# A change to a kernel

A Trainium2 kernel in raw Bass. Each change is traced through the code before it is run; then its result is given, and at the end why.

## The inputs

From the reference program:

~~~python
D_MODEL = 1024
BATCH = 1
SEQ = 256
DEPTH = 2
MOBA_HEADS = 8
MOBA_HEAD_DIM = D_MODEL // 16
MOBA_WIDTH = MOBA_HEADS * MOBA_HEAD_DIM
MOBA_BLOCK = 256
MOBA_TOPK = 3
MOBA_Q_CHUNK = 64
ROPE_THETA = 10000.0
GLA_HEADS = 4
GLA_DK = D_MODEL // 16
GLA_DV = D_MODEL // 8
GLA_KW = GLA_HEADS * GLA_DK
GLA_VW = GLA_HEADS * GLA_DV
GLA_RANK = 16
GLA_TEMP = 16.0
GLA_CHUNK = 64
CONV_CH = D_MODEL // 2
CONV_WIDTH = 31
D_FF = 4 * D_MODEL
N_BRANCH = 3
EPS = 1e-6
NEG = -1e30
IN_SIZES = (MOBA_WIDTH, MOBA_WIDTH, MOBA_WIDTH,
            GLA_KW, GLA_KW, GLA_VW, GLA_RANK, GLA_VW,
            CONV_CH, CONV_CH,
            N_BRANCH * D_MODEL)
IN_WIDTH = sum(IN_SIZES)
kernel_name = 'hybrid_moba_gla_conformer_gated'
_drawn_inputs = setup_inputs
def setup_inputs(seed: int = 0) -> dict:
    key = jax.random.key(seed)
    ks = jax.random.split(key, 24)
    f32 = jnp.float32
    def nrm(k, shape, fan_in):
        return jax.random.normal(k, shape, f32) * (fan_in ** -0.5)
    def gain(k, shape):
        return 1.0 + 0.02 * jax.random.normal(k, shape, f32)
    def bias(k, shape, s):
        return s * jax.random.normal(k, shape, f32)
    L = DEPTH
    return {
        'x': jax.random.normal(ks[0], (BATCH, SEQ, D_MODEL), f32),
        'positions': jnp.broadcast_to(jnp.arange(SEQ, dtype=jnp.int32), (BATCH, SEQ)),
        'g_mix_pre': gain(ks[1], (L, D_MODEL)),
        'w_in': nrm(ks[2], (L, D_MODEL, IN_WIDTH), D_MODEL),
        'b_gate': bias(ks[3], (L, N_BRANCH * D_MODEL), 0.1),
        'w_gla_a2': nrm(ks[4], (L, GLA_RANK, GLA_KW), GLA_RANK),
        'b_gla_a': bias(ks[5], (L, GLA_KW), 0.1),
        'g_gla_norm': gain(ks[6], (L, GLA_DV)),
        'w_dw': nrm(ks[7], (L, CONV_WIDTH, CONV_CH), CONV_WIDTH),
        'b_dw': bias(ks[8], (L, CONV_CH), 0.02),
        'g_conv_ln': gain(ks[9], (L, CONV_CH)),
        'b_conv_ln': bias(ks[10], (L, CONV_CH), 0.02),
        'w_moba_o': nrm(ks[11], (L, MOBA_WIDTH, D_MODEL), MOBA_WIDTH),
        'w_gla_o': nrm(ks[12], (L, GLA_VW, D_MODEL), GLA_VW),
        'w_conv_o': nrm(ks[13], (L, CONV_CH, D_MODEL), CONV_CH),
        'w_mix_out': nrm(ks[14], (L, D_MODEL, D_MODEL), D_MODEL),
        'g_mix_post': gain(ks[15], (L, D_MODEL)),
        'g_mlp_pre': gain(ks[16], (L, D_MODEL)),
        'w_mlp_up': nrm(ks[17], (L, D_MODEL, D_FF), D_MODEL),
        'w_mlp_down': nrm(ks[18], (L, D_FF, D_MODEL), D_FF),
        'g_mlp_post': gain(ks[19], (L, D_MODEL)),
    }
def setup_inputs(seed=0):
    import zlib
    import numpy as np
    out = dict(_drawn_inputs(seed))
    spreads = {}
    factors = {'g_gla_norm': 14.829,
     'g_conv_ln': 12.802,
     'b_conv_ln': 13.503,
     'g_mlp_pre': 3.018,
     'g_mlp_post': 3.361,
     'g_mix_post': 2.84}
    for name, (base, spread) in spreads.items():
        noise = np.random.default_rng([zlib.crc32(name.encode()), seed]).standard_normal(out[name].shape)
        drawn = base * np.exp(spread * noise) if base else spread * noise
        out[name] = __import__('jax').numpy.asarray(drawn.astype(out[name].dtype))
    for name, factor in factors.items():
        out[name] = (out[name] * factor).astype(out[name].dtype)
    return out
~~~

## The kernel

This version passes the check below. Parts that the changes do not touch are left out, as marked.

~~~python
from contextlib import ExitStack
import concourse.bass as bass
from concourse import mybir
F32 = mybir.dt.float32
F32R = mybir.dt.float32r
I32 = mybir.dt.int32
ACT = mybir.ActivationFunctionType
ALU = mybir.AluOpType
AX = mybir.AxisListType
P = 128
D = 1024
S = 256
T = S // P
DEPTH = 2
KC = D // P
EPS = 1e-6
NEG = -1e30
HEADS = 8
DH = 64
PAIRS = HEADS // 2
GH = 4
GDK = 64
GDV = 128
RANK = 16
CHUNK = 64
CH = 512
CC = CH // P
TAPS = 31
FF = 4096
HALF = DH // 2
COLS = 512
# ... lines 32 to 44 left out
GROUPS = (
# ... lines 46 to 56 left out
STRIPS = []
# ... lines 58 to 63 left out
LAST_STRIP = {g: u for u, (g, j, first, last) in enumerate(STRIPS) if last}
assert NS % RAW_SLOTS == 0 and NS % SPLIT_SLOTS == 0 and len(GROUPS) % 2 == 0
LEVELS = [0, 32, 16, 8, 4, 2, 1]
JOBS_OF = {
# ... lines 68 to 74 left out
for _i in range(len(LEVELS)):
    JOBS_OF[f"level{_i}"] = [f"lev{_i}_{hh}" for hh in range(2)]
for _i in range(3):
    JOBS_OF[f"state{_i}"] = [f"st{_i}"]
for _i in range(PAIRS):
# ... lines 80 to 82 left out
for _i in range(8):
    JOBS_OF[f"hid_turn{_i}"] = [f"h0_{_i}", f"h1_{_i}"]
AFTER = {}
def place(u, *steps):
    AFTER.setdefault(u, []).extend(steps)
# ... lines 88 to 96 left out
for _i in range(1, len(LEVELS) + 1):
    _u = 12 + 2 * _i
# ... lines 99 to 110 left out
place(28, ("use", "kd_turn"))
place(29, "k_turn", "state0")
place(30, ("use", "k_turn"), ("use", "state0"), "state1")
place(31, ("use", "state1"), "state2")
# ... lines 115 to 144 stand in the diff
    for u in range(FIRST_TAP, LAST_TAP + 1):
        g, _, _, last = STRIPS[u]
        steps = [s if isinstance(s, str) else s[1] for s in AFTER.get(u, []) if s not in JOBS_OF]
        load[u] = SPLIT_COST + sum(COST.get(s.rstrip("0123456789"), 0.0) for s in steps)
# ... lines 149 to 151 left out
    while True:
# ... lines 153 to 159 left out
        if tap == TAPS:
            return spots
# ... lines 162 to 177 stand in the diff
    by_tile[LAST_STRIP["w21"] - 3] = "w20"
    by_tile[NS - 4] = "dn0"
    spots = tap_spots()
    def rest(u):
        steps = []
# ... lines 183 to 186 left out
        g, _, _, last = STRIPS[u]
        if last and g not in ("w20", "w21", "mo0", "mo1", "dn0", "dn1"):
            steps.append(("evac", (g, tuple(range(T)))))
        return steps + AFTER.get(u, []) + [("tap", k) for k in spots.get(u, [])]
    plan = []
    for u in range(SPLIT_SLOTS):
        plan += [("hi", u)] + ([("lo", u)] if u < SPLIT_SLOTS - 1 else [])
        if u == 0:
            plan += ["pre_turn0", ("use", "pre_turn0")]
    u = 0
# ... lines 197 to 205 stand in the diff
            plan += [("mm", (u, 0)), ("mm", (u, 1))] + rest(u)
            u += 1
    return plan
# ... lines 209 to 222 left out
    def __init__(self, sem, per_layer, primed=0):
        self.sem, self.per_layer, self.primed = sem, per_layer, primed
    def at(self, layer, k):
        assert 1 <= k + self.primed
        return self.sem, layer * self.per_layer + (k + self.primed)
def trunk(nc, x, positions, inv_freq, packed, w_in, b_gate, w_a2, g_gla, w_moba_o, w_gla_o, w_conv_o,
# ... lines 229 to 232 left out
    with ctx:
        def sb(name, shape, dt=F32, where=ctx):
            return where.enter_context(nc.sbuf_tensor(name, shape, dt))
        def signal(name, per_layer, primed=0):
            return Signal(ctx.enter_context(nc.semaphore(name)), per_layer, primed)
        resid = sb("resid", [P, T, D])
        xs = sb("xs", [P, T, D])
        act_h = sb("act_h", [P, KC, S], F32R)
        act_l = sb("act_l", [P, KC, S], F32R)
        raw = sb("raw", [P, RAW_SLOTS, 2, COLS])
# ... lines 243 to 257 stand in the diff
        keep = sb("keep", [P, 2 * S])
        lmask = sb("lmask", [P, len(LEVELS), P], mybir.dt.int16)
# ... lines 260 to 262 left out
        tmp = sb("tmp", [P, T, COLS])
        stats = sb("stats", [P, 96])
# ... lines 265 to 272 left out
        brT_h = [sb(f"br{i}_h", [P, CC, S], F32R, mixers) for i in range(2)]
        brT_l = [sb(f"br{i}_l", [P, CC, S], F32R, mixers) for i in range(2)]
# ... lines 275 to 287 left out
        slr = sb("slr", [P, T, COLS], where=mixers)
        u_nat = sb("u_nat", [P, T, COLS], where=mixers)
        cgs = sb("cgs", [P, T, COLS], where=mixers)
        uT = sb("uT", [P, CC, S], where=mixers)
        acc = sb("acc", [P, CC, S], where=mixers)
        gate = sb("gate", [P, T, D], where=mixers)
# ... lines 294 to 297 left out
        bank = [ctx.enter_context(nc.psum_tensor(f"bank{i}", [P, COLS], F32)) for i in range(8)]
# ... lines 299 to 302 left out
        square = u_nat[:, :, :].rearrange("p t n -> p (t n)").rearrange("p (c s) -> p c s", c=CC)
        exps = [ex[:], decay]
        var, rst, rsc = (cgs[:, i // 2, (i % 2) * S:(i % 2) * S + S] for i in range(3))
        x_in = [signal(f"x_in{t}", 0) for t in range(T)]
        tile0_done = signal("tile0_done", len(GROUPS))
# ... lines 308 to 313 left out
        acc_read = [signal(f"acc_read{i}", len(GROUPS) // 2, 1) for i in range(4)]
        job_done = [signal(f"job_done{i}", JOBS_PER_BANK) for i in range(JOB_BANKS)]
# ... lines 316 to 322 stand in the diff
        la_in = signal("la_in", 16)
        consts = signal("consts", 0)
# ... lines 325 to 330 left out
        layer_in = signal("layer_in", T)
        squares = signal("squares", 2 * T)
        rstd_in = signal("rstd_in", 2)
        la_hi = signal("la_hi", 1)
# ... lines 335 to 337 left out
        u_in = signal("u_in", 1)
# ... lines 339 to 354 left out
        gate_sig = signal("gate_sig", 6)
# ... lines 356 to 359 left out
        ln_in = signal("ln_in", 1)
        ln_sig = signal("ln_sig", 1)
        silu_in = signal("silu_in", 1)
        conv_hi = signal("conv_hi", 1)
        conv_split = signal("conv_split", 1)
        y_squares = signal("y_squares", 2 * T)
        resid_in = signal("resid_in", 2 * T)
        hid_sq = signal("hid_sq", 8)
        out_in = signal("out_in", 0)
        V_STEPS, A_STEPS = 420, 30
        v_steps = signal("v_steps", V_STEPS)
        a_steps = signal("a_steps", A_STEPS)
        def job_bank(job):
            return JOB_NO[job] % JOB_BANKS
        def job_ps(job):
            return bank[4 + job_bank(job)]
        def job_k(job):
            return JOB_NO[job] // JOB_BANKS + 1
        def group_bank(g, t):
            return 2 * (GROUP_NO[g] % 2) + t
        def group_ps(g, t):
            return bank[group_bank(g, t)]
        def group_k(g):
            return GROUP_NO[g] // 2 + 1
        def heads(ap, n):
            return ap.rearrange("p (h n) -> p h n", h=n)
        block = ctx.enter_context(nc.Block())
        @block.sync
        def _(sp):
            for t in range(T):
                sp.dma_start(resid[:, t, :], x[0, t * P:(t + 1) * P, :]).then_inc(x_in[t].sem, 16)
            with sp.Fori(0, DEPTH) as l:
                for u, (g, j, first, last) in enumerate(STRIPS):
                    _, w, c0, _, _ = GROUPS[GROUP_NO[g]]
                    sp.wait_ge(*strip_split.at(l, u + 1 - RAW_SLOTS))
                    sp.sem_inc(passed.sem, 1)
# ... lines 396 to 398 left out
            for t in range(T):
                sp.wait_ge(*resid_in.at(DEPTH - 1, T + t + 1))
                sp.dma_start(out[0, t * P:(t + 1) * P, :], resid[:, t, :]).then_inc(out_in.sem, 16)
# ... lines 402 to 407 stand in the diff
                if not first:
                    pool.wait_ge(*la_split.at(l - 1, 1))
                pool.dma_start(la_raw[:], w_in[bass.ds(l, 1), :, C_LA:C_LA + RANK]
                               .rearrange("l (c p) n -> p (l c) n", p=P)).then_inc(la_in.sem, 16)
# ... lines 412 to 419 stand in the diff
                        g = f"g{BRANCHES[n - 1]}1"
                        for t in range(T):
                            pool.wait_ge(*acc_read[group_bank(g, t)].at(l, group_k(g)))
                    pool.dma_start(bg[:], b_gate[bass.ds(l, 1), b * D:(b + 1) * D].partition_broadcast(P))\
                        .then_inc(bg_in.sem, 16)
                    if n == 0:
                        if not first:
                            pool.wait_ge(*resid_in.at(l - 1, 2 * T))
                        pool.dma_start(gpost[:], g_mix_post[bass.ds(l, 1), :].partition_broadcast(P))\
                            .then_inc(gpost_in.sem, 16)
                pool.wait_ge(*resid_in.at(l, T))
                pool.dma_start(gpost[:], g_mlp_post[bass.ds(l, 1), :].partition_broadcast(P))\
                    .then_inc(gpost_in.sem, 16)
            steps = 0
            def own(ins):
                nonlocal steps
                ins.then_inc(pool_steps.sem, 1)
                steps += 1
                pool.wait_ge(pool_steps.sem, steps)
            own(pool.memset(ident[:], 0.0))
# ... lines 440 to 445 stand in the diff
                own(pool.affine_select(out=causal[:, i, :], in_=causal[:, i, :], compare_op=ALU.is_ge, fill=NEG,
                                       base=0, pattern=[[-1, P]], channel_multiplier=1))
            own(pool.memset(keep[:], 1.0))
# ... lines 449 to 468 left out
        def _(act):
# ... lines 470 to 473 left out
            with act.Fori(0, DEPTH) as l:
# ... lines 475 to 478 left out
                def group_wait(g, t):
                    if t == 0:
                        act.wait_ge(*tile0_done.at(l, GROUP_NO[g] + 1))
                    else:
                        act.wait_ge(*strip_used.at(l, LAST_STRIP[g] + 1))
                def own(ins):
                    nonlocal a_count
                    ins.then_inc(a_steps.sem, 1)
                    a_count += 1
                    act.wait_ge(*a_steps.at(l, a_count))
                def row_squares(src, t, c, dst):
                    return act.activation(xs[:, t, c:c + src.shape[-1]], src, ACT.Square, accum_out=dst)
# ... lines 491 to 495 left out
                def tile_hi(jobs, t, gains=None):
                    for i, job in enumerate(jobs):
# ... lines 498 to 504 stand in the diff
                                                      job_ps(job)[:, c * P:(c + 1) * P], ACT.Copy,
                                                      scale=param(gains, 4 * i + c))
# ... lines 507 to 512 stand in the diff
                    if kind == "hi":
# ... lines 514 to 517 left out
                    elif kind == "evac":
                        g, tiles = arg
# ... lines 520 to 523 left out
                        if g in ("ca", "lqk", "lv", "mv"):
                            dst = {"ca": u_nat, "lqk": u_nat, "lv": lv, "mv": v}[g]
                            for t in tiles:
                                group_wait(g, t)
                                act.activation(dst[:, t, :], group_ps(g, t)[:], ACT.Copy, scale=rstd(t))\
                                    .then_inc(acc_read[group_bank(g, t)].sem, 1)
# ... lines 530 to 547 stand in the diff
                                act.activation(hid[:, int(g[2]) % 2, t, :], group_ps(g, t)[:], ACT.Relu,
                                               scale=rstd(t)).then_inc(acc_read[group_bank(g, t)].sem, 1)
                    elif kind.startswith("squares"):
                        for t in range(T):
                            if n:
                                act.wait_ge(*resid_in.at(l, t + 1))
                            else:
                                act.wait_ge(*layer_in.at(l, t + 1))
                            row_squares(resid[:, t, :], t, 0, stats[:, t:t + 1]).then_inc(squares.sem, 1)
# ... lines 557 to 563 stand in the diff
                        act.activation(decay_e, decay, ACT.Abs).then_inc(decay_exp.sem, 1)
                        act.wait_ge(*decay_exp.at(l, 1))
                        act.activation(decay_e, decay_e, ACT.Exp, scale=-1.0).then_inc(decay_exp.sem, 1)
                        act.wait_ge(*decay_exp.at(l, 2))
                        act.activation(decay_e, decay_e, ACT.Ln, bias=1.0).then_inc(decay_exp.sem, 1)
                    elif kind == "tap" and arg == 0:
                        for c in range(CC):
                            last = act.activation(acc[:, c, :], uT[:, c, :], ACT.Identity,
                                                  scale=param("w_dw", c * TAPS + TAPS - 1), bias=param("b_dw", c))
                        last.then_inc(tap0.sem, 1)
                    elif kind.startswith("level_sub"):
                        act.wait_ge(*expo.at(l, n))
                        act.activation(exps[n % 2], exps[n % 2], ACT.Exp, scale=1.0 / 16.0).then_inc(expd.sem, 1)
                        if n == len(LEVELS):
                            act.activation(eG[:], cum[:], ACT.Exp, scale=1.0 / 16.0).then_inc(eg_in.sem, 1)
                    elif kind.startswith("norm"):
                        act.wait_ge(*p_recip.at(l, n + 1))
                        for i, (lo, hi) in enumerate(ROW_BLOCKS):
                            last = act.activation(pr[:, n % 2, lo:hi, :], pr[:, n % 2, lo:hi, :], ACT.Copy,
                                                  scale=stats[:, 68 + 4 * (n % 2) + i:69 + 4 * (n % 2) + i])
                        last.then_inc(p_norm.sem, 1)
                    elif kind == "ln_affine":
                        act.wait_ge(*ln_in.at(l, 1))
                        for c in range(CC):
# ... lines 588 to 598 stand in the diff
                            last = row_squares(group_ps(g, n)[:], n, c * COLS, stats[:, 4 + 2 * n + c:5 + 2 * n + c])
                            if c == 0:
                                own(last)
                        last.then_inc(y_squares.sem, 1)
                        act.wait_ge(*y_squares.at(l, {"post_mix": 0, "post_mlp": T}[kind[:-1]] + n + 1))
                    elif kind == "use":
                        jobs = JOBS_OF[arg]
                        n = int(arg[-1]) if arg[-1].isdigit() else None
                        if arg.startswith("pre_turn"):
                            if n == 0:
                                act.wait_ge(*pk_in.at(l, 16))
# ... lines 610 to 613 left out
                            tile_hi(jobs, n)
# ... lines 615 to 632 stand in the diff
                                    act.wait_ge(*job_read[job_bank(job)].at(l, job_k(job)))
# ... lines 634 to 672 left out
                        elif arg == "ln_mean":
                            act.wait_ge(*centred.at(l, 1))
                            act.activation(square, acc[:], ACT.Square).then_inc(ch_sq.sem, 1)
# ... lines 676 to 678 left out
                act.sem_inc(a_steps.sem, A_STEPS - a_count)
# ... lines 680 to 688 stand in the diff
            n_setup = 0
            def own(ins):
                nonlocal n_setup
                ins.then_inc(setup_v.sem, 1)
                n_setup += 1
                dve.wait_ge(setup_v.sem, n_setup)
# ... lines 695 to 729 left out
            with dve.Fori(0, DEPTH) as l:
                count = 0
                hi_count = 0
                def step_done(ins):
                    nonlocal count
                    ins.then_inc(v_steps.sem, 1)
                    count += 1
                    return count
                def after(k):
                    dve.wait_ge(*v_steps.at(l, k))
                def chain(ins):
                    after(step_done(ins))
                def job_wait(job):
                    dve.wait_ge(*job_done[job_bank(job)].at(l, job_k(job)))
                def group_wait(g, t):
                    if t == 0:
                        dve.wait_ge(*tile0_done.at(l, GROUP_NO[g] + 1))
                    else:
                        dve.wait_ge(*strip_used.at(l, LAST_STRIP[g] + 1))
                def rstd(t):
                    return stats[:, 64 + t:65 + t]
# ... lines 751 to 767 left out
                def tile_lo(jobs, t, gains=None):
                    nonlocal hi_count
                    for i, job in enumerate(jobs):
                        hi_count += 1
# ... lines 772 to 779 stand in the diff
                                    out=act_l[:, 4 * i + c, cols], in0=job_ps(job)[:, c * P:(c + 1) * P],
                                    scalar=param(gains, 4 * i + c), in1=act_h[:, 4 * i + c, cols].bitcast(F32),
                                    op0=ALU.mult, op1=ALU.subtract)
                        last.then_inc(job_read[job_bank(job)].sem, 1)
                tap_no = {}
                for step in PLAN:
# ... lines 786 to 792 left out
                    elif kind == "evac":
                        g, tiles = arg
                        if g == "cg":
# ... lines 796 to 802 stand in the diff
                                src = heads(group_ps(g, t)[:], 2 * HEADS)
                                c_b = cos_t[:, t:t + 1, :].to_broadcast([P, 2 * HEADS, HALF])
                                s_b = sin_t[:, t:t + 1, :].to_broadcast([P, 2 * HEADS, HALF])
# ... lines 806 to 811 left out
                                group_wait(g, t)
                                step_done(dve.scalar_tensor_tensor(out=heads(xc, 2 * HEADS), in0=src, scalar=rstd(t),
                                                                   in1=c_b, op0=ALU.mult, op1=ALU.mult))
                                dve.scalar_tensor_tensor(out=heads(xn, 2 * HEADS), in0=src, scalar=rstd(t), in1=s_b,
                                                         op0=ALU.mult, op1=ALU.mult)\
                                    .then_inc(acc_read[group_bank(g, t)].sem, 1)
                                after(count)
                                dve.wait_ge(*acc_read[group_bank(g, t)].at(l, group_k(g)))
                                xc4 = xc.rearrange("p (h two n) -> p h two n", two=2, n=HALF)
                                xn4 = xn.rearrange("p (h two n) -> p h two n", two=2, n=HALF)
                                dst = xs[:, t, at:at + 512].rearrange("p (h two n) -> p h two n", two=2, n=HALF)
                                dve.tensor_tensor(dst[:, :, 0, :], xc4[:, :, 0, :], xn4[:, :, 1, :], ALU.subtract)
                                last = dve.tensor_tensor(dst[:, :, 1, :], xc4[:, :, 1, :], xn4[:, :, 0, :],
                                                         ALU.add)
                                if t == 0:
# ... lines 827 to 844 stand in the diff
                            for t in tiles:
                                group_wait(g, t)
                                dve.scalar_tensor_tensor(out=gate[:, t, c * COLS:(c + 1) * COLS],
                                                         in0=group_ps(g, t)[:], scalar=rstd(t),
                                                         in1=bg[:, c * COLS:(c + 1) * COLS], op0=ALU.mult,
                                                         op1=ALU.add).then_inc(acc_read[group_bank(g, t)].sem, 1)
                            for t in tiles:
                                dve.wait_ge(*acc_read[group_bank(g, t)].at(l, group_k(g)))
                            dve.sem_inc(gate_in.sem, 1)
                        elif g[0] == "w":
                            b, c = BRANCHES.index(int(g[1])), int(g[2])
# ... lines 856 to 864 stand in the diff
                                if b:
                                    last = dve.tensor_tensor(mix, mix, tmp[:, t, :], ALU.add)
# ... lines 867 to 870 left out
                        elif g.startswith("up"):
                            for t in tiles:
                                dve.wait_ge(*acc_read[group_bank(g, t)].at(l, group_k(g)))
                            h = hid[:, int(g[2]) % 2]
                            dve.tensor_tensor(h, h, h, ALU.mult).then_inc(hid_sq.sem, 1)
                    elif kind.startswith("rstd"):
# ... lines 877 to 886 stand in the diff
                        chain(dve.scalar_tensor_tensor(out=ex[:], in0=decay, scalar=0.0, in1=decay_e,
                                                       op0=ALU.min, op1=ALU.subtract))
# ... lines 889 to 923 left out
                        dve.tensor_tensor(ks[:, 1], lkT[:], exps[1], ALU.mult).then_inc(scaled.sem, 1)
# ... lines 925 to 931 stand in the diff
                        for hh in range(2):
# ... lines 933 to 944 left out
                    elif kind == "tap" and arg:
# ... lines 946 to 948 left out
                        for c in range(CC):
                            if k > 1:
                                after(tap_no[c])
                            ins = dve.scalar_tensor_tensor(
# ... lines 953 to 957 left out
                            else:
# ... lines 959 to 986 stand in the diff
                    elif kind == "use":
                        jobs = JOBS_OF[arg]
                        n = int(arg[-1]) if arg[-1].isdigit() else None
                        if arg.startswith("pre_turn"):
                            if n == 0:
                                dve.wait_ge(*pk_in.at(l, 16))
# ... lines 993 to 1073 left out
        def _(pe):
            pe.wait_ge(ident_in.sem, 1)
            with pe.Fori(0, DEPTH) as l:
# ... lines 1077 to 1100 left out
                for step in PLAN:
# ... lines 1102 to 1148 left out
                    elif kind == "la":
                        ps = job_start("la")
                        pe.wait_ge(*la_split.at(l, 1))
                        for t in range(T):
# ... lines 1153 to 1172 stand in the diff
                                                         start=True, stop=True))
                    elif kind == "u_turn":
                        pe.wait_ge(*u_in.at(l, 1))
                        turn(JOBS_OF[kind], u_nat)
                    elif kind == "l_turn":
                        for t in range(T):
                            pe.wait_ge(*acc_read[group_bank("lqk", t)].at(l, group_k("lqk")))
                        turn(JOBS_OF[kind], u_nat)
                    elif kind in JOBS_OF and kind.startswith("level"):
# ... lines 1182 to 1187 left out
                        for hh in range(2):
                            ps = job_start(f"lev{n}_{hh}")
# ... lines 1190 to 1301 left out
def kernel(**inputs):
# ... lines 1303 to 1319 left out
    for name in _IN_ORDER:
        arrays[name + "_dram"] = data[name]
        args.append(nc.dram_tensor(name + "_dram", data[name].shape, mybir.dt.from_np(data[name].dtype),
# ... lines 1323 to 1327 left out
~~~

## The check

Each version is built for the chip and then run in the instruction-level simulator with its race detector on. The run must end, and the outputs must be finite and agree with the reference within bounds. A version can fail by a data race, a semaphore race, a deadlock, NaN or inf, wrong values, a read of memory that it has not written, or a refusal by the build. The simulator fills memory that was never written with NaN and refuses most reads of bytes that still belong to an earlier tile. The race detector takes semaphore waits and drains, with what follows from them, as order. Queue order serves between TensorE's matmuls and transposes, except in the row-tile case below; on another engine it does not order a compute instruction's write after an earlier compute instruction's read, whatever the distance. It also counts as data races, when nothing orders them, two engines on one PSUM bank and 32-partition quadrant, reads included; two matmuls from different row tiles of one tiling mode into one bank and quadrant; and two Pool instructions in which different Q7 cores both read or both write the same 16 partitions, the cores being counted from each operand's start partition. A wait on an engine's compute instruction covers its earlier compute instructions. Most reads of SBUF or PSUM bytes last written under another tensor's name are refused, padding included.

## Change 1, to the kernel above

~~~diff
--- before.py
+++ after.py
@@ -115,30 +115,30 @@
 place(32, ("use", "state2"))
 place(33, "g_out", ("use", "g_out"))
 place(34, "g_rstd", "g_scale")
-place(35, "g_turn")
-place(36, ("use", "g_turn"))
 for _i in range(PAIRS):
     _u = 34 + 4 * _i
     place(_u, f"scores{_i}")
     place(_u + 1, ("use", f"scores{_i}"))
     place(_u + 2, f"norm{_i}")
-    place(_u + 3, f"probs{_i}", ("use", f"probs{_i}"))
-    place(_u + 4, f"values{_i}")
-    place(_u + 5, ("use", f"values{_i}"))
-place(57, "ln_mean")
-place(58, ("use", "ln_mean"), "ln_var")
-place(59, ("use", "ln_var"))
-place(60, "ln_affine")
-place(61, "ln_silu")
-place(62, "ln_hi")
-place(63, "ln_lo")
+    place(_u + 4, f"probs{_i}", ("use", f"probs{_i}"))
+    place(_u + 5, f"values{_i}", ("use", f"values{_i}"))
+place(36, "g_turn")
+place(37, ("use", "g_turn"))
+place(55, "ln_mean")
+place(56, ("use", "ln_mean"))
+place(57, "ln_var")
+place(58, ("use", "ln_var"))
+place(59, "ln_affine")
+place(60, "ln_silu")
+place(61, "ln_hi")
+place(62, "ln_lo")
 for _i in range(8):
-    place(LAST_STRIP[f"up{_i}"] + 1, f"hid_turn{_i}", ("use", f"hid_turn{_i}"))
+    place(LAST_STRIP[f"up{_i}"] + 2, f"hid_turn{_i}", ("use", f"hid_turn{_i}"))
 COST = {"evac_mq": 3.7, "evac_mk": 3.7, "evac_lr": 2.4, "evac_cg": 1.1, "evac_g": 1.2, "evac_w": 2.3,
         "decay": 0.8, "cumulate": 1.2, "level_sub": 0.7, "level_mul": 1.2, "level": 1.2, "inter_mul": 1.2,
         "state": 0.5, "g_rstd": 0.8, "g_scale": 2.1, "g_turn": 1.2, "scores": 1.9, "norm": 0.2, "values": 0.3}
 SPLIT_COST, TAP_COST = 1.13, 1.5
-FIRST_TAP, LAST_TAP = 10, 55
+FIRST_TAP, LAST_TAP = 10, 53
 ROW_BLOCKS = [(0, 1), (3, 4), (1, 3), (4, 6)]
 def tap_spots():
     load = {}
@@ -162,16 +162,17 @@
         pace += 0.02
 def build_plan():
     between = {
-        "ca": ["pre_turn1", ("use", "pre_turn1"), "squares0", "rstd0"],
-        "w20": [("evac", ("w20", (0,))), ("evac", ("w21", (0,)))],
-        "mo0": ["mix_turn1", ("use", "mix_turn1")],
-        "mo1": ["post_mix0"],
-        "up0": ["mlp_turn1", ("use", "mlp_turn1"), "squares1", "rstd1"],
-        "dn0": ["post_mlp0"],
+        "ca": (2, ["pre_turn1", ("use", "pre_turn1"), "squares0", "rstd0"]),
+        "w20": (4, [("evac", ("w20", (0,))), ("evac", ("w21", (0,)))]),
+        "mo0": (3, ["mix_turn1", ("use", "mix_turn1")]),
+        "mo1": (4, ["post_mix0"]),
+        "up0": (3, ["mlp_turn1", ("use", "mlp_turn1"), "squares1", "rstd1"]),
+        "dn0": (4, ["post_mlp0"]),
     }
+    taken = {"w20": (3, ("use", "mix_turn0")), "mo1": (2, ("use", "mlp_turn0"))}
     behind = {
-        "w20": ["mix_turn0", ("use", "mix_turn0"), ("evac", ("w20", (1,))), ("evac", ("w21", (1,)))],
-        "mo1": ["mlp_turn0", ("use", "mlp_turn0"), "post_mix1"],
+        "w20": ["mix_turn0", ("evac", ("w20", (1,))), ("evac", ("w21", (1,)))],
+        "mo1": ["mlp_turn0", "post_mix1"],
         "dn0": ["post_mlp1"],
     }
     by_tile = {LAST_STRIP[g] - 3: g for g in ("ca", "mo0", "mo1", "up0")}
@@ -197,9 +198,12 @@
     while u < NS:
         if u in by_tile:
             block, g = range(u, u + 4), by_tile[u]
-            plan += [("mm", (v, 0)) for v in block] + between[g]
+            n, steps = between[g]
+            plan += [("mm", (v, 0)) for v in block[:n]] + steps + [("mm", (v, 0)) for v in block[n:]]
             for v in block:
                 plan += [("mm", (v, 1))] + rest(v)
+                if g in taken and v == u + taken[g][0] - 1:
+                    plan.append(taken[g][1])
             plan += behind.get(g, [])
             u += 4
         else:
@@ -243,15 +247,14 @@
         w_h = sb("w_h", [P, SPLIT_SLOTS, 2, COLS], F32R)
         w_l = sb("w_l", [P, SPLIT_SLOTS, 2, COLS], F32R)
         pk = sb("pk", [P, PACK_W])
-        a2 = sb("a2", [RANK, 2 * P])
+        a2 = sb("a2", [2 * RANK, 2 * P])
         bg = sb("bg", [P, D])
         gpost = sb("gpost", [P, D])
         ggla = sb("ggla", [P, GDV])
         la_raw = sb("la_raw", [P, KC, RANK])
-        la_h = sb("la_h", [P, KC, RANK], F32R)
-        la_l = sb("la_l", [P, KC, RANK], F32R)
-        la_nat = sb("la_nat", [P, T, RANK])
-        laT = sb("laT", [RANK, S])
+        la_w = sb("la_w", [P, KC, 2, RANK], F32R)
+        la_nat = sb("la_nat", [P, T, 2 * RANK])
+        laT = sb("laT", [2 * RANK, S])
         ident = sb("ident", [P, P])
         over_ch = sb("over_ch", [P, P])
         causal = sb("causal", [P, 3, P])
@@ -316,7 +319,7 @@
         job_read = [signal(f"job_read{i}", JOBS_PER_BANK, 1) for i in range(JOB_BANKS)]
         job_hi = signal("job_hi", 3 * 2 * T + 2 + PAIRS + 16)
         pk_in = signal("pk_in", 16)
-        a2_in = signal("a2_in", 16)
+        a2_in = signal("a2_in", 32)
         bg_in = signal("bg_in", 48)
         gpost_in = signal("gpost_in", 32)
         ggla_in = signal("ggla_in", 16)
@@ -402,6 +405,7 @@
             sp.wait_ge(out_in.sem, 16 * T)
         @block.gpsimd
         def _(pool):
+            pool.dma_start(pk[:], packed[0]).then_inc(pk_in.sem, 16)
             pool.dma_start(inv_f[:], inv_freq).then_inc(freq_in.sem, 16)
             pool.dma_start(pos_i[:], positions).then_inc(pos_in.sem, 16)
             def load(l, first):
@@ -412,8 +416,10 @@
                 if not first:
                     for j in JOBS_OF["mlp_turn1"]:
                         pool.wait_ge(*job_read[job_bank(j)].at(l - 1, job_k(j)))
-                pool.dma_start(pk[:], packed[bass.ds(l, 1)].rearrange("l p n -> p (l n)")).then_inc(pk_in.sem, 16)
-                pool.dma_start(a2[:], w_a2[bass.ds(l, 1)].rearrange("l r n -> r (l n)")).then_inc(a2_in.sem, 16)
+                    pool.dma_start(pk[:], packed[bass.ds(l, 1)].rearrange("l p n -> p (l n)")).then_inc(pk_in.sem, 16)
+                for i in range(2):
+                    pool.dma_start(a2[i * RANK:(i + 1) * RANK, :], w_a2[bass.ds(l, 1)].rearrange("l r n -> r (l n)"))\
+                        .then_inc(a2_in.sem, 16)
                 pool.dma_start(ggla[:], g_gla[bass.ds(l, 1), :].partition_broadcast(P)).then_inc(ggla_in.sem, 16)
                 for n, b in enumerate(BRANCHES):
                     if n:
@@ -440,6 +446,9 @@
             own(pool.affine_select(out=ident[:], in_=ident[:], compare_op=ALU.not_equal, fill=1.0, base=0,
                                    pattern=[[-1, P]], channel_multiplier=1))
             pool.sem_inc(ident_in.sem, 1)
+            for t in range(T):
+                pool.wait_ge(x_in[t].sem, 16)
+                pool.sem_inc(layer_in.sem, 1)
             own(pool.memset(over_ch[:], 1.0 / CH))
             own(pool.memset(causal[:], 0.0))
             for i in (0, 2):
@@ -498,7 +507,7 @@
                         job_wait(job)
                         if gains is None:
                             last = act.activation(act_h[:, 4 * i:4 * i + 4, t * P:(t + 1) * P],
-                                                  heads(job_ps(job)[:], 4), ACT.Copy)
+                                                  heads(job_ps(job)[:], 4), ACT.Copy, scale=0.5)
                         else:
                             for c in range(4):
                                 last = act.activation(act_h[:, 4 * i + c, t * P:(t + 1) * P],
@@ -507,6 +516,8 @@
                         last.then_inc(job_hi.sem, 1)
                 def rstd(t):
                     return stats[:, 64 + t:65 + t]
+                def half_rstd(t):
+                    return stats[:, 66 + t:67 + t]
                 for step in PLAN:
                     kind, arg = step if isinstance(step, tuple) else (step, None)
                     n = int(kind[-1]) if kind[-1].isdigit() else None
@@ -530,18 +541,18 @@
                         elif g == "cg":
                             for t in tiles:
                                 group_wait(g, t)
-                                act.activation(cgs[:, t, :], group_ps(g, t)[:], ACT.Sigmoid, scale=rstd(t))\
+                                act.activation(cgs[:, t, :], group_ps(g, t)[:], ACT.Tanh, scale=half_rstd(t))\
                                     .then_inc(acc_read[group_bank(g, t)].sem, 1)
                         elif g == "lr":
                             for t in tiles:
                                 group_wait(g, t)
-                                act.activation(slr[:, t, :], group_ps(g, t)[:], ACT.Sigmoid, scale=rstd(t))\
+                                act.activation(slr[:, t, :], group_ps(g, t)[:], ACT.Tanh, scale=half_rstd(t))\
                                     .then_inc(lr_sig.sem, 1)
                         elif g[0] == "g":
                             c = int(g[2])
                             act.wait_ge(*gate_in.at(l, 2 * BRANCHES.index(int(g[1])) + c + 1))
                             act.activation(gate[:, :, c * COLS:(c + 1) * COLS], gate[:, :, c * COLS:(c + 1) * COLS],
-                                           ACT.Sigmoid).then_inc(gate_sig.sem, 1)
+                                           ACT.Tanh, scale=0.5).then_inc(gate_sig.sem, 1)
                         elif g.startswith("up"):
                             for t in tiles:
                                 group_wait(g, t)
@@ -557,7 +568,7 @@
                             act.wait_ge(*squares.at(l, T * n + t + 1))
                     elif kind == "la_round":
                         act.wait_ge(*la_in.at(l, 16))
-                        act.activation(la_h[:], la_raw[:], ACT.Copy).then_inc(la_hi.sem, 1)
+                        act.activation(la_w[:, :, 0, :], la_raw[:], ACT.Copy).then_inc(la_hi.sem, 1)
                     elif kind == "cumulate":
                         for i in range(2):
                             act.wait_ge(*job_read[job_bank(f"dec{i}")].at(l, job_k(f"dec{i}")))
@@ -588,11 +599,11 @@
                             last = act.activation(acc[:, c, :], acc[:, c, :], ACT.Identity,
                                                   scale=param("g_ln", c), bias=param("b_ln", c))
                         own(last)
-                        act.activation(square, acc[:], ACT.Sigmoid).then_inc(ln_sig.sem, 1)
+                        act.activation(square, acc[:], ACT.Tanh, scale=0.5).then_inc(ln_sig.sem, 1)
                     elif kind == "ln_hi":
                         act.wait_ge(*silu_in.at(l, 1))
                         act.wait_ge(*strip_used.at(l, LAST_STRIP["w11"] + 1))
-                        act.activation(brT_h[1][:], acc[:], ACT.Copy).then_inc(conv_hi.sem, 1)
+                        act.activation(brT_h[1][:], acc[:], ACT.Copy, scale=0.5).then_inc(conv_hi.sem, 1)
                     elif kind.startswith(("post_mix", "post_mlp")):
                         for c, g in enumerate(("mo0", "mo1") if kind[:-1] == "post_mix" else ("dn0", "dn1")):
                             group_wait(g, n)
@@ -615,18 +626,19 @@
                         elif arg == "la":
                             job_wait("la")
                             for t in range(T):
-                                last = act.activation(la_nat[:, t, :], job_ps("la")[:, t * RANK:(t + 1) * RANK],
+                                last = act.activation(la_nat[:, t, :], job_ps("la")[:, 2 * t * RANK:2 * (t + 1) * RANK],
                                                       ACT.Copy, scale=rstd(t))
                             last.then_inc(job_read[job_bank("la")].sem, 1)
                         elif arg == "la_turn":
                             job_wait("laT")
-                            act.activation(laT[:], job_ps("laT")[0:RANK, 0:S], ACT.Copy)\
+                            act.activation(laT[:], job_ps("laT")[0:2 * RANK, 0:S], ACT.Copy)\
                                 .then_inc(job_read[job_bank("laT")].sem, 1)
                         elif arg in ("u_turn", "q_turn", "k_turn"):
                             dst = {"u_turn": uT, "q_turn": qT, "k_turn": kT}[arg]
                             for i, job in enumerate(jobs):
                                 job_wait(job)
-                                last = act.activation(dst[:, 2 * i:2 * i + 2, :], heads(job_ps(job)[:], 2), ACT.Copy)
+                                last = act.activation(dst[:, 2 * i:2 * i + 2, :], heads(job_ps(job)[:], 2), ACT.Copy,
+                                                      scale=0.5 if arg == "u_turn" else 1.0)
                                 last.then_inc(job_read[job_bank(job)].sem, 1)
                             if arg == "u_turn":
                                 for job in jobs:
@@ -680,9 +692,6 @@
         @block.vector
         def _(dve):
             dve.sem_inc(strip_split.sem, RAW_SLOTS)
-            for t in range(T):
-                dve.wait_ge(x_in[t].sem, 16)
-                dve.sem_inc(layer_in.sem, 1)
             for i in range(4):
                 dve.sem_inc(acc_read[i].sem, 1)
                 dve.sem_inc(job_read[i].sem, 1)
@@ -772,8 +781,9 @@
                         dve.wait_ge(*job_hi.at(l, hi_count))
                         cols = slice(t * P, (t + 1) * P)
                         if gains is None:
-                            last = dve.tensor_tensor(act_l[:, 4 * i:4 * i + 4, cols], heads(job_ps(job)[:], 4),
-                                                     act_h[:, 4 * i:4 * i + 4, cols].bitcast(F32), ALU.subtract)
+                            last = dve.scalar_tensor_tensor(
+                                out=act_l[:, 4 * i:4 * i + 4, cols], in0=heads(job_ps(job)[:], 4), scalar=0.5,
+                                in1=act_h[:, 4 * i:4 * i + 4, cols].bitcast(F32), op0=ALU.mult, op1=ALU.subtract)
                         else:
                             for c in range(4):
                                 last = dve.scalar_tensor_tensor(
@@ -796,7 +806,8 @@
                             for t in tiles:
                                 dve.wait_ge(*acc_read[group_bank("ca", t)].at(l, group_k("ca")))
                                 dve.wait_ge(*acc_read[group_bank("cg", t)].at(l, group_k("cg")))
-                            dve.tensor_tensor(u_nat[:], u_nat[:], cgs[:], ALU.mult).then_inc(u_in.sem, 1)
+                            dve.scalar_tensor_tensor(out=u_nat[:], in0=cgs[:], scalar=1.0, in1=u_nat[:], op0=ALU.add,
+                                                     op1=ALU.mult).then_inc(u_in.sem, 1)
                         elif g in ("mq", "mk"):
                             at = 0 if g == "mq" else 512
                             for t in tiles:
@@ -827,18 +838,18 @@
                                     step_done(last)
                             last.then_inc(rope_out.sem, 1)
                         elif g == "lr":
+                            dve.wait_ge(*ggla_in.at(l, 16))
                             for t in tiles:
                                 dve.wait_ge(*lr_sig.at(l, t + 1))
+                                step_done(dve.scalar_tensor_tensor(
+                                    out=heads(slr[:, t, :], GH), in0=heads(slr[:, t, :], GH), scalar=1.0,
+                                    in1=ggla[:, :].rearrange("p (a n) -> p a n", a=1).to_broadcast([P, GH, GDV]),
+                                    op0=ALU.add, op1=ALU.mult))
+                            for t in tiles:
+                                after(count - T + 1 + t)
                                 dve.scalar_tensor_tensor(out=slr[:, t, :], in0=group_ps(g, t)[:], scalar=rstd(t),
                                                          in1=slr[:, t, :], op0=ALU.mult, op1=ALU.mult)\
                                     .then_inc(acc_read[group_bank(g, t)].sem, 1)
-                            dve.wait_ge(*ggla_in.at(l, 16))
-                            for t in tiles:
-                                dve.wait_ge(*acc_read[group_bank(g, t)].at(l, group_k(g)))
-                                step_done(dve.tensor_tensor(
-                                    heads(slr[:, t, :], GH), heads(slr[:, t, :], GH),
-                                    ggla[:, :].rearrange("p (a n) -> p a n", a=1).to_broadcast([P, GH, GDV]),
-                                    ALU.mult))
                         elif g[0] == "g":
                             b, c = BRANCHES.index(int(g[1])), int(g[2])
                             dve.wait_ge(*bg_in.at(l, 16 * (b + 1)))
@@ -856,9 +867,10 @@
                             dve.wait_ge(*gate_sig.at(l, 2 * b + c + 1))
                             for t in tiles:
                                 group_wait(g, t)
-                                dve.tensor_tensor(tmp[:, t, :] if b else xs[:, t, c * COLS:(c + 1) * COLS],
-                                                  group_ps(g, t)[:], gate[:, t, c * COLS:(c + 1) * COLS],
-                                                  ALU.mult).then_inc(acc_read[group_bank(g, t)].sem, 1)
+                                dve.scalar_tensor_tensor(
+                                    out=tmp[:, t, :] if b else xs[:, t, c * COLS:(c + 1) * COLS],
+                                    in0=gate[:, t, c * COLS:(c + 1) * COLS], scalar=1.0, in1=group_ps(g, t)[:],
+                                    op0=ALU.add, op1=ALU.mult).then_inc(acc_read[group_bank(g, t)].sem, 1)
                             for t in tiles:
                                 mix = xs[:, t, c * COLS:(c + 1) * COLS]
                                 dve.wait_ge(*acc_read[group_bank(g, t)].at(l, group_k(g)))
@@ -877,10 +889,11 @@
                         dve.wait_ge(*squares.at(l, T * (n + 1)))
                         chain(dve.tensor_scalar(stats[:, 2:4], stats[:, 0:2], 1.0 / D, EPS, ALU.mult, ALU.add))
                         rsqrt(stats[:, 2:4], stats[:, 64:66], stats[:, 66:68])
+                        chain(dve.tensor_scalar(stats[:, 66:68], stats[:, 64:66], 0.5, None, ALU.mult))
                         dve.sem_inc(rstd_in.sem, 1)
                     elif kind == "la_round":
                         dve.wait_ge(*la_hi.at(l, 1))
-                        dve.tensor_tensor(la_l[:], la_raw[:], la_h[:].bitcast(F32), ALU.subtract)\
+                        dve.tensor_tensor(la_w[:, :, 1, :], la_raw[:], la_w[:, :, 0, :].bitcast(F32), ALU.subtract)\
                             .then_inc(la_split.sem, 1)
                     elif kind == "cumulate":
                         dve.wait_ge(*decay_exp.at(l, 3))
@@ -925,7 +938,7 @@
                     elif kind == "g_rstd":
                         dve.wait_ge(*g_squares.at(l, 2))
                         m = T * GH
-                        chain(dve.tensor_scalar(stats[:, 24:24 + m], stats[:, 16:16 + m], 1.0 / GDV, EPS,
+                        chain(dve.tensor_scalar(stats[:, 24:24 + m], stats[:, 16:16 + m], 4.0 / GDV, 4.0 * EPS,
                                                 ALU.mult, ALU.add))
                         rsqrt(stats[:, 24:24 + m], stats[:, 32:32 + m], stats[:, 16:16 + m])
                     elif kind == "g_scale":
@@ -959,28 +972,31 @@
                                 tap_no[c] = step_done(ins)
                     elif kind == "ln_silu":
                         dve.wait_ge(*ln_sig.at(l, 1))
-                        dve.tensor_tensor(acc[:], acc[:], square, ALU.mult).then_inc(silu_in.sem, 1)
+                        dve.scalar_tensor_tensor(out=acc[:], in0=square, scalar=1.0, in1=acc[:], op0=ALU.add,
+                                                 op1=ALU.mult).then_inc(silu_in.sem, 1)
                     elif kind == "ln_lo":
                         dve.wait_ge(*conv_hi.at(l, 1))
-                        dve.tensor_tensor(brT_l[1][:], acc[:], brT_h[1][:].bitcast(F32), ALU.subtract)\
+                        dve.scalar_tensor_tensor(out=brT_l[1][:], in0=acc[:], scalar=0.5,
+                                                 in1=brT_h[1][:].bitcast(F32), op0=ALU.mult, op1=ALU.subtract)\
                             .then_inc(conv_split.sem, 1)
                     elif kind.startswith(("post_mix", "post_mlp")):
                         m, gs = (0, ("mo0", "mo1")) if kind[:-1] == "post_mix" else (1, ("dn0", "dn1"))
+                        dve.wait_ge(*gpost_in.at(l, 16 * (m + 1)))
+                        for c, g in enumerate(gs):
+                            group_wait(g, n)
+                            step_done(dve.tensor_tensor(tmp[:, c, :], group_ps(g, n)[:],
+                                                        gpost[:, c * COLS:(c + 1) * COLS], ALU.mult))
                         dve.wait_ge(*y_squares.at(l, T * m + n + 1))
                         y2 = stats[:, 4 + 2 * n:6 + 2 * n]
                         va, y, tm = (stats[:, 8 + 3 * n + i:9 + 3 * n + i] for i in range(3))
                         chain(dve.tensor_tensor(va, y2[:, 0:1], y2[:, 1:2], ALU.add))
+                        for g in gs:
+                            dve.sem_inc(acc_read[group_bank(g, n)].sem, 1)
                         chain(dve.tensor_scalar(va, va, 1.0 / D, EPS, ALU.mult, ALU.add))
                         rsqrt(va, y, tm)
-                        dve.wait_ge(*gpost_in.at(l, 16 * (m + 1)))
-                        for c, g in enumerate(gs):
-                            dve.scalar_tensor_tensor(out=tmp[:, c, :], in0=group_ps(g, n)[:], scalar=y,
-                                                     in1=gpost[:, c * COLS:(c + 1) * COLS], op0=ALU.mult,
-                                                     op1=ALU.mult).then_inc(acc_read[group_bank(g, n)].sem, 1)
-                        for c, g in enumerate(gs):
-                            dve.wait_ge(*acc_read[group_bank(g, n)].at(l, group_k(g)))
-                        dve.tensor_tensor(resid[:, n, :], resid[:, n, :], tmp[:].rearrange("p t n -> p (t n)"),
-                                          ALU.add).then_inc(resid_in.sem, 1)
+                        dve.scalar_tensor_tensor(out=resid[:, n, :], in0=tmp[:].rearrange("p t n -> p (t n)"), scalar=y,
+                                                 in1=resid[:, n, :], op0=ALU.mult, op1=ALU.add)\
+                            .then_inc(resid_in.sem, 1)
                         dve.wait_ge(*resid_in.at(l, T * m + n + 1))
                         if m:
                             dve.sem_inc(layer_in.sem, 1)
@@ -1153,20 +1169,21 @@
                             for c in range(KC):
                                 s_h = act_h[:, c, t * P:(t + 1) * P]
                                 s_l = act_l[:, c, t * P:(t + 1) * P]
-                                dst = ps[:, t * RANK:(t + 1) * RANK]
-                                pe.matmul(dst, s_h, la_h[:, c, :], start=c == 0, stop=False)
-                                pe.matmul(dst, s_h, la_l[:, c, :], start=False, stop=False)
-                                last = pe.matmul(dst, s_l, la_h[:, c, :], start=False, stop=c == KC - 1)
+                                dst = ps[:, 2 * t * RANK:2 * (t + 1) * RANK]
+                                pe.matmul(dst, s_h, la_w[:, c].rearrange("p a r -> p (a r)"), start=c == 0,
+                                          stop=False, skip_group_check=True)
+                                last = pe.matmul(dst[:, 0:RANK], s_l, la_w[:, c, 0, :], start=False,
+                                                 stop=c == KC - 1, skip_group_check=True)
                         job_end("la", last)
                     elif kind == "la_turn":
                         ps = job_start("laT")
                         jobs_read(["la"], "laT")
                         for t in range(T):
-                            last = pe.transpose(ps[0:RANK, t * P:(t + 1) * P], la_nat[:, t, :], ident[:])
+                            last = pe.transpose(ps[0:2 * RANK, t * P:(t + 1) * P], la_nat[:, t, :], ident[:])
                         job_end("laT", last)
                     elif kind == "decay":
                         jobs_read(["laT"], "dec0")
-                        pe.wait_ge(*a2_in.at(l, 16))
+                        pe.wait_ge(*a2_in.at(l, 32))
                         for i in range(2):
                             ps = job_start(f"dec{i}")
                             job_end(f"dec{i}", pe.matmul(ps[:, 0:S], a2[:, i * P:(i + 1) * P], laT[:],
~~~

### Trace

1. Hunks in order.
- Placement: `g_turn` 35/36 to 36/37; `probs` to `_u + 4`, `values` with its use to `_u + 5`; the `ln_*` steps earlier; `hid_turn` to +2; `LAST_TAP` 55 to 53.
- `build_plan`: `between` carries a position, and `taken` pulls `use mix_turn0` and `use mlp_turn0` into the block.
- Buffers: `a2` and `laT` have 32 partitions, `la_nat` is [P, 2, 32], and `la_w` replaces `la_h`/`la_l`.
- `a2_in` counts 32 per layer.
- Pool: `pk` of layer 0 is loaded first, `a2` is loaded twice, and Pool now raises `layer_in`.
- ACT: Sigmoid becomes Tanh with half scale; 0.5 in `tile_hi`, `u_turn` and `ln_hi`; new `half_rstd`, `stats[:, 66:68]`.
- DVE: `tile_lo`, `cg`, `lr`, `w`, `rstd`, `g_rstd`, `ln_silu`, `ln_lo`, and a reordered `post_mix`/`post_mlp`.
- PE: the `la` matmuls, `la_turn`, and the `a2_in` wait.

2. Scaling: does every doubled value get halved? sigmoid(x) = (tanh(x/2) + 1)/2.
- `cg` gives 2u, and `u_turn` copies with 0.5.
- The gates give a doubled sum in `xs`, and `tile_hi`/`tile_lo` with `gains is None` apply 0.5.
- `ln_silu` gives 2·silu; `ln_hi` and `ln_lo` both apply 0.5.
- `lr` gives 2·silu·gain; `g_rstd` uses 4/GDV and 4·EPS, which halves the reciprocal root.
- The other users of `tile_hi` are left out. The printed arithmetic agrees.

3. `stats[:, 66:68]`: is the half value clobbered? It was the scratch argument of `rsqrt`, and a chained `tensor_scalar` now writes it from 64:66 before `rstd_in` rises. `norm` starts at column 68. The `rstd1` overwrite follows `squares1` on ACT, which comes after the `cg` and `lr` reads. That closes.

4. `lr` on DVE: with `count` = c+2 after the first loop, `after(count - T + 1 + t)` gives c+1 for t=0 and c+2 for t=1, matching each tile's first step. The waits on `lr_sig` for both tiles precede both PSUM reads, so ACT has left those banks. Later readers of `slr` come after chained waits in `g_rstd`, and a wait covers the engine's earlier instructions.

5. `la`: for each c, s_h times 32 columns gives hh in columns 0–15 and hl in 16–31; s_l times `la_w[:, c, 0, :]` adds to 0–15. At t=1, `start` clears bits and not the data of t=0, as the Trainium skill's PSUM page says. `laT` then has 32 rows, and `a2` repeated in rows 0–15 and 16–31 sums both parts. Both DMAs add 16, so `a2_in.at(l, 32)` waits for 32 and then 64. `la_w` is fully written by the ACT and DVE halves before `la_split`.

6. `layer_in` by two engines: Pool raises it to 1 and 2 after `x_in`. DVE raises it at `post_mlp`, which depends on `squares0`, which waited for those values. The orders do not mix. `pk` of layer 0 adds 16 once, and the layer 1 load stays behind the `mlp_turn1` reads.

7. `taken`: for w20 the order is four `mm(v, 0)`, the two tile 0 evacuations, `mm(u,1)`, `mm(u+1,1)`, `mm(u+2,1)`, the use, `mm(u+3,1)`, then `mix_turn0`. ACT and DVE reach the use early and block. Can PE still arrive? Strip u+3 was already consumed for tile 0, so its splits exist, and xs tile 0 was finished by the evacuations in `between`. PE reaches `mix_turn0`. The same holds for mo1, with `post_mix0` ahead of the use. `act_h` tile 0 columns are overwritten only after the turn, hence after their matmuls. No cycle is printed.

8. Attention placement: at strip 38 come `probs0`, its use, then `scores1`; at 39 `values0`, its use, then the use of `scores1`. A cycle would need `scores1` to hold the bank of `values0`. The job counts per step are left out, so nothing is established from this.

9. `post_mix`/`post_mlp`. The earlier DVE code began with `dve.wait_ge(*y_squares.at(l, T * m + n + 1))` and read `group_ps(g, n)` only after it. The new code first does `dve.wait_ge(*gpost_in.at(l, 16 * (m + 1)))`, then `group_wait(g, n)` and `dve.tensor_tensor(tmp[:, c, :], group_ps(g, n)[:], ...)`. The `y_squares` wait follows both reads.
ACT in the same step does `group_wait(g, n)` and `row_squares(group_ps(g, n)[:], ...)`. For n=0 both engines wait on `tile0_done` of mo0 and then of mo1, raised by PE.

10. Does anything separate them? Take `post_mix0`, l=0, c=0. ACT reads all 128 partitions of `group_ps("mo0", 0)`; DVE reads the same bank. ACT's `own(last)` raises `a_steps`, for which DVE has no printed wait here. `y_squares` rises only after c=1. `gpost_in` comes from a Pool DMA issued at the layer's start and says nothing about ACT's square. No wait of ACT on the DVE read stands before its own reads: `acc_read` is raised later, and ACT's `y_squares` wait concerns itself. For c=1 the pair in the mo1 bank is equally open.
The Trainium skill's PSUM page states that two engines on one bank and quadrant collide even when both only read, and it names ScalarE read with VectorE read. The checker counts reads too. The pairs recur in `post_mix1` (tile 1 through `strip_used`) and in `post_mlp0`/`post_mlp1`.

11. The rest of the post step: `acc_read` now rises after a chained step behind `y_squares`, covering ACT's squares and DVE's reads, so PE's bank reuse is guarded. `tmp` times `y` plus `resid` matches the old value. That repairs nothing about the concurrent reads.

12. Ranking: the gate scaling, the `la` packing and the moved turns close where printed. The job banks in step 8 remain unproved. The unordered ACT and DVE reads of one PSUM bank exist on every schedule and are met first in layer 0's `post_mix0`. The forecast is a report of a PSUM bank conflict there.

Verdict before the run: it fails with a data race (chance of passing: 4 in 100).

### Result

The version failed with a data race.

~~~text
PsumBankConflict: PSUM bank conflict (core 0): Activation READ(bank0) and the earlier DVE READ(bank0) both use PSUM bank 0, partitions 0-31, and nothing orders them: the earlier instruction is DVE instruction #426 and engine Activation is only synchronized with DVE instructions through #421.
Prior Instruction I-4236 : DVE TensorTensor wait:S[tile0_done]>=R[DVE_tmp_4233] out=[dt.float32@tmp_set:[[1024, 128], [1, 512]]] in=[dt.float32@bank0_set:[[512, 128], [1, 512]], dt.float32@gpost_set:[[1024, 128], [1, 512]]] op=AluOpType.mult  update:S[v_steps]++1
Current Instruction I-2135 : ACT Activation wait:S[tile0_done]>=R[Activation_tmp_2132] out=[dt.float32@xs_set:[[2048, 128], [1, 512]], dt.float32@stats_set+4:[[96, 128], [1, 1]]] in=[dt.float32@bank0_set:[[512, 128], [1, 512]], 0, 1, 0] func=ActivationFunctionType.Square  update:S[a_steps]++1
~~~

## Trying a fix

Steps 9 and 10 found it. In `post_mix0`, DVE #426 is the `gpost` product from bank0; the ACT `Square` reading bank0 knows DVE only through #421. A repair must order both engines' reads: `y_squares`, waited on before the products, does so for all four post steps.

~~~diff
--- before.py
+++ after.py
@@ -982,4 +982,5 @@
                     elif kind.startswith(("post_mix", "post_mlp")):
                         m, gs = (0, ("mo0", "mo1")) if kind[:-1] == "post_mix" else (1, ("dn0", "dn1"))
+                        dve.wait_ge(*y_squares.at(l, T * m + n + 1))
                         dve.wait_ge(*gpost_in.at(l, 16 * (m + 1)))
                         for c, g in enumerate(gs):
@@ -987,5 +988,4 @@
                             step_done(dve.tensor_tensor(tmp[:, c, :], group_ps(g, n)[:],
                                                         gpost[:, c * COLS:(c + 1) * COLS], ALU.mult))
-                        dve.wait_ge(*y_squares.at(l, T * m + n + 1))
                         y2 = stats[:, 4 + 2 * n:6 + 2 * n]
                         va, y, tm = (stats[:, 8 + 3 * n + i:9 + 3 * n + i] for i in range(3))
~~~

`y_squares` rises on the second square, after `own(last)` has closed the first, so both ACT reads precede both DVE products. ACT needs nothing from the products to raise it, so no cycle arises, and no count changes. The chained sum still covers the products before `acc_read` rises. The remaining risk is a second fault in the moved turns, the MLP or layer 1, which the first stop could have hidden. Chance of passing: 84 in 100.

The patched version passed the check.

The pass confirms that `y_squares` before the products separates both pairs of reads; it proves nothing of a chip, where the patched version was not run. The fault is cured with more order than needed: the product on the first bank now also waits for ACT's square on the second, so that overlap is given up. A signal per square would keep it. The try's `post_mix0` is likely: the message does not name the step, and its operands (`xs` at tile 0, column 4 of `stats`, `gpost` at its start) fit the first square and product of either `post_mix0` or `post_mlp0`.

## Why change 1 failed

The rule comes from the message and the Trainium skill's PSUM page: two engines on one bank and quadrant conflict even when both only read.

In the first kernel `dve.wait_ge(*y_squares.at(l, T * m + n + 1))` stood before both DVE reads, and it kept them behind ACT's squares.

A chip would be harmed if the reads overlap: the page measured ScalarE and VectorE reads of one bank and quadrant giving `PSUM_COLLISION` and mostly wrong data. This kernel on a chip is not run.

The trace in hindsight. Steps 9 and 10 decided it, and they hold.

Step 8 rested on left-out job counts. The patched version keeps that placement and ran to its end, so no deadlock lies there in the simulator. Step 2 left other `tile_hi` users open, and the same pass settles the values within the check's bounds. Step 12's `post_mix0` of layer 0 is likely, but the message names neither the group nor the layer.

To carry over. When a change moves one engine's PSUM read ahead of a semaphore wait, check whether that wait also kept another engine's read of the same bank and quadrant apart, since two reads conflict too.
